# A change to a kernel

A Trainium2 kernel in raw Bass. Each change is traced through the code before it is run; then its result is given, and at the end why.

## The inputs

From the reference program:

~~~python
D_MODEL = 2048
BATCH = 1
SEQ = 256
DEPTH = 2
N_A_LAYERS = DEPTH // 2
N_B_LAYERS = DEPTH - N_A_LAYERS
RWKV_HEAD = 64
RWKV_HEADS = D_MODEL // RWKV_HEAD
D_DECAY_LORA = max(32, int(round(1.8 * D_MODEL ** 0.5 / 32)) * 32)
D_AAA_LORA = max(32, int(round(1.8 * D_MODEL ** 0.5 / 32)) * 32)
D_GATE_LORA = max(32, int(round(0.6 * D_MODEL ** 0.8 / 32)) * 32)
GN_EPS = 64e-5
MOBA_HEAD_DIM = 128
MOBA_HEADS = D_MODEL // MOBA_HEAD_DIM
MOBA_BLOCK = 256
MOBA_TOPK = 3
MOBA_Q_CHUNK = 32
NEG = -1e30
D_FF = ((8 * D_MODEL // 3 + 255) // 256) * 256
ALPHA = (2 * DEPTH) ** 0.25
BETA = (8 * DEPTH) ** -0.25
LN_EPS = 1e-5
kernel_name = "yoco_rwkv7_moba_deepnorm"
_drawn_inputs = setup_inputs
def setup_inputs(seed: int = 0) -> dict:
    key = jax.random.key(seed)
    ks = iter(jax.random.split(key, 40))
    f32 = jnp.float32
    D, F, H, N = D_MODEL, D_FF, RWKV_HEADS, RWKV_HEAD
    A, Bn = N_A_LAYERS, N_B_LAYERS
    HD = MOBA_HEADS * MOBA_HEAD_DIM
    def dense(shape, fan_in, scale=1.0):
        return jax.random.normal(next(ks), shape, f32) * (scale * fan_in ** -0.5)
    def noise(shape, s):
        return jax.random.normal(next(ks), shape, f32) * s
    ratio = jnp.arange(D, dtype=f32) / (D - 1)
    w0_base = -6.0 + 5.0 * ratio ** 0.85 + 0.5
    return {
        "x": jax.random.normal(next(ks), (BATCH, SEQ, D), f32),
        "a_mix": jax.random.uniform(next(ks), (A, 6, D), f32, 0.1, 0.9),
        "a_w_r": dense((A, D, D), D),
        "a_w_k": dense((A, D, D), D),
        "a_w_v": dense((A, D, D), D),
        "a_w_o": dense((A, D, D), D, BETA),
        "a_w0": w0_base[None, :] + noise((A, D), 0.1),
        "a_w1": dense((A, D, D_DECAY_LORA), D, 0.1),
        "a_w2": dense((A, D_DECAY_LORA, D), D_DECAY_LORA, 0.1),
        "a_a0": noise((A, D), 0.1),
        "a_a1": dense((A, D, D_AAA_LORA), D, 0.1),
        "a_a2": dense((A, D_AAA_LORA, D), D_AAA_LORA, 0.1),
        "a_g1": dense((A, D, D_GATE_LORA), D),
        "a_g2": dense((A, D_GATE_LORA, D), D_GATE_LORA),
        "a_k_k": 0.85 + noise((A, D), 0.02),
        "a_k_a": 1.0 + noise((A, D), 0.02),
        "a_r_k": -0.04 + noise((A, H, N), 0.02),
        "a_lnx_w": 1.0 + noise((A, D), 0.02),
        "a_lnx_b": noise((A, D), 0.02),
        "kv_w_k": dense((D, HD), D),
        "kv_w_v": dense((D, HD), D),
        "b_w_q": dense((Bn, D, HD), D),
        "b_w_o": dense((Bn, HD, D), HD, BETA),
        "ffn_w_gate": dense((DEPTH, D, F), D),
        "ffn_w_up": dense((DEPTH, D, F), D),
        "ffn_w_down": dense((DEPTH, F, D), F, BETA),
        "ln1_w": 1.0 + noise((DEPTH, D), 0.02),
        "ln1_b": noise((DEPTH, D), 0.02),
        "ln2_w": 1.0 + noise((DEPTH, D), 0.02),
        "ln2_b": noise((DEPTH, D), 0.02),
    }
def setup_inputs(seed=0):
    import zlib
    import numpy as np
    out = dict(_drawn_inputs(seed))
    spreads = {}
    factors = {'a_w1': 8.0,
     'a_w2': 8.0,
     'a_a0': 5.771,
     'a_a1': 8.0,
     'a_a2': 8.0,
     'a_k_k': 8.0,
     'a_k_a': 8.0,
     'a_r_k': 7.811,
     'a_lnx_w': 8.0,
     'a_lnx_b': 8.0}
    for name, (base, spread) in spreads.items():
        noise = np.random.default_rng([zlib.crc32(name.encode()), seed]).standard_normal(out[name].shape)
        drawn = base * np.exp(spread * noise) if base else spread * noise
        out[name] = __import__('jax').numpy.asarray(drawn.astype(out[name].dtype))
    for name, factor in factors.items():
        out[name] = (out[name] * factor).astype(out[name].dtype)
    return out
~~~

## The kernel

This version passes the check below. Parts that the changes do not touch are left out, as marked.

~~~python
from contextlib import ExitStack
import numpy as np
import concourse.bass as bass
from concourse import mybir
F32 = mybir.dt.float32
F32R = mybir.dt.float32r
ALU = mybir.AluOpType
ACT = mybir.ActivationFunctionType
AX = mybir.AxisListType
P = 128
D = 2048
T = 256
TT = T // P
KT = D // P
# ... lines 15 to 19 left out
KC = 2
# ... lines 21 to 23 left out
FK = 4
FU = FK * 2
# ... lines 26 to 97 left out
class Count:
    def __init__(self, sem):
        self.sem, self.base, self.n = sem, 0, 0
    def up(self, ins):
        ins.then_inc(self.sem, 1)
# ... lines 103 to 112 left out
def trunk(nc, x, rows, rwkv_rows, lora, w, consts, ln_rows, y):
    with ExitStack() as ctx:
        def sem(name):
            return ctx.enter_context(nc.semaphore(name))
# ... lines 117 to 143 left out
            big = sb("big", [P, 124 * 256], stack=early)
# ... lines 145 to 155 left out
        KB = 256
# ... lines 157 to 163 left out
        KN_ = carve(big, 56 * KB, TT, D)
        A_ = carve(big, 72 * KB, TT, D)
        xT = carve(big, 88 * KB, KT, T + 1)
        V_ = carve(big, 88 * KB, TT, D)
        xxT = carve(big, 104 * KB + KB // 2, KT, T)
        LK = big[:, 16 * KB:96 * KB].rearrange("p (n x) -> p n x", n=2)
        rowsn = carve(big, 121 * KB, P)
        rowsl = carve(big, 122 * KB, P)
        xn = K_
        w1 = carve(big, 56 * KB, KT, LR)
        a1 = carve(big, 62 * KB, KT, LR)
        g1 = carve(big, 40 * KB, KT, LG)
        w2 = carve(big, 0, D)
        a2 = carve(big, 8 * KB, D)
        places = {"a2t": [a2t, 0, 28 * KB], "rec2": [rec2, 0, 8192]}
        def tmp(place, *shape):
            n = int(np.prod(shape))
            p = places[place]
            p[1] += n
            assert p[1] <= p[2], place
            return carve(p[0], p[1] - n, *shape)
        masks = carve(big, 121 * KB, C_CAP - C_TI)
        def mask(at, *shape):
            return carve(masks, at - C_TI, *shape)
        tri_i, ind, eye64 = mask(C_TI, P), mask(C_IND, 2), mask(C_I64, CHUNK)
        mask_lv, mask_ar = mask(C_LM, LEVELS, CHUNK), mask(C_AR, 2 * CHUNK)
        G = [tmp(place, 8 * 4 * CHUNK).rearrange("p (l x t n h c) -> p l x t n h c", l=2, x=2, t=TT, n=2, h=2) for place in ("rec2", "a2t")]
        RI = [tmp(place, 2, 4, 3, CHUNK) for place in ("rec2", "a2t")]
        XT = [tmp(place, 2, 4 * CHUNK) for place in ("rec2", "a2t")]
        X, Z, XS = tmp("rec2", 2, 4 * CHUNK), tmp("rec2", 2, 4 * CHUNK), tmp("rec2", 4 * CHUNK)
        BK = tmp("rec2", 2, 2, TT, P)
        UHW = tmp("a2t", 2, 4, 2, CHUNK)
        MQ = tmp("a2t", 2, 3, P)
        S = tmp("a2t", 2, 3, CHUNK)
        PC = carve(pad_ring, 0, 3, 2, 4)
        y_sq = carve(big, 32 * KB, TT, 2 * P)
        parb, parw = carve(a2t, 28 * KB, 2, 2 * P), carve(a2t, 30 * KB, 2, 2 * P)
        g2p = [tmp("rec2", 2, 2 * P) for _ in range(3)]
        E = carve(big, 36 * KB, 2, TT, 2 * P)
        BH = (A_, K_)
        rk = carve(big, 32 * KB, NB)
        ntmp = carve(big, 36 * KB, TT, NB)
        zf = carve(big, 104 * KB + KB // 2, WHOLE * KC, T)
        rawf = raw[:].rearrange("p s k n -> p s (k n)").rearrange("p s (k n) -> p s k n", k=FK)
        H = carve(common, 0, TT, D)
        Zn = carve(common, 16 * KB, TT, D)
        hF = carve(a2t, KT * T, KT, T)
        gtmp = carve(common, 32 * KB, TT, NB)
        wb = carve(big, 40 * KB, 2, D)
        wb_last = carve(a2t, 0, 2, D)
        Kn = carve(big, 40 * KB, TT, D)
        Vn = carve(big, 56 * KB, TT, D)
        Qn = carve(big, 72 * KB, TT, D)
        okept = carve(big, 88 * KB, KEPT, 2, T)
        QKT = [carve(big, (100 + 4 * n) * KB, 2, 4 * P) for n in range(2)]
        Sm = [carve(big, (108 + 3 * n) * KB, 2, 3 * P) for n in range(2)]
        PT = [carve(big, (114 + 3 * n) * KB, 2, 3 * P) for n in range(2)]
        cap = carve(big, 120 * KB, 3 * P)
        raw_landed = [sem(f"raw_landed{s}") for s in range(RING)]
        hi_done, split_done, chunk_used = sem("hi_done"), sem("split_done"), sem("chunk_used")
        bank_free = [sem("bank_free0"), sem("bank_free1")]
# ... lines 225 to 232 stand in the diff
        dve_step = sem("dve_step")
        masks_in, h0_in, wb_in, cap_in = (sem(n) for n in ("masks_in", "h0_in", "wb_in", "cap_in"))
        cum_made, cum_read, decay_done, nat_done = (sem(n) for n in ("cum_made", "cum_read", "decay_done", "nat_done"))
        ix_set, iz_made, iz_set, ixt_made, ixt_set, first_set, moved = (
            sem(n) for n in ("ix_set", "iz_made", "iz_set", "ixt_made", "ixt_set", "first_set", "moved"))
        y_centred, y_squared = sem("y_centred"), sem("y_squared")
        names = ("tr_made arT_set bkT_set g_made g_set av_made av_set uhw_made uhw_set "
                 "post_made s_made s_set y_made y_set")
        lq = [{n: sem(f"lane{s}_{n}") for n in names.split()} for s in range(2)]
        zz_done, idle_set, y_normed, pool_step = (sem(n) for n in ("zz_done", "idle_set", "y_normed", "pool_step"))
        parb_in, parw_in = ([sem(f"{n}{s}") for s in range(2)] for n in ("parb_in", "parw_in"))
        g2_in = [sem(f"g2_in{s}") for s in range(3)]
        bonus_set, last_z = sem("bonus_set"), sem("last_z")
        npar_in, rk_in, sq_asked, sq_done = (sem(n) for n in ("npar_in", "rk_in", "sq_asked", "sq_done"))
        fill_landed = [sem(f"fill_landed{s}") for s in range(RING)]
        fill_used, fill_copied = sem("fill_used"), sem("fill_copied")
        ix_turned, xt_kept = sem("ix_turned"), sem("xt_kept")
        nk_done = sem("nk_done")
        gate_made, gate_kept = sem("gate_made"), sem("gate_kept")
        z_tr, z_tr_done = sem("z_tr"), sem("z_tr_done")
        zt_kept, zhi_done, w_used = sem("zt_kept"), sem("zhi_done"), sem("w_used")
        tile_done = sem("tile_done")
        xhat_done, ln_tr, ln_aff, ln_hi, h_done = (sem(n) for n in ("xhat_done", "ln_tr", "ln_aff", "ln_hi", "h_done"))
        h_tr, hhi_done, hlo_done = (sem(n) for n in ("h_tr", "hhi_done", "hlo_done"))
        qk_tr, qkt_set, s_made, nm_set, p_set, p_normed, pt_made, pt_set, o_made, o_kept, ohi_set, olo_set, s_read = (
            sem(n) for n in ("qk_tr", "qkt_set", "s_made", "nm_set", "p_set", "p_normed", "pt_made", "pt_set", "o_made", "o_kept", "ohi_set", "olo_set", "s_read"))
        y_out = sem("y_out")
        block = ctx.enter_context(nc.Block())
        @block.sync
        def _(sp):
            def chunk(c, s, src):
                if not isinstance(c, int) or c >= RING:
                    sp.wait_ge(split_done, c - (RING - 1))
                sp.dma_start(raw[:, s], src.rearrange("(k p) n -> p k n", p=P)).then_inc(raw_landed[s], 16)
            def stream(c0, mats, kt, col):
                for n, m in enumerate(mats):
                    for j in range(kt // KC):
                        c = n * (kt // KC) + j
                        chunk(c0 + c, c % RING, m[j * KC * P:(j + 1) * KC * P, col])
            def stream_first(c0, m):
                for ch in range(CJ):
                    if RING <= ch < RING + PLAIN:
                        sp.wait_ge(chunk_used, c0 + ch - RING + 1)
                    chunk(c0 + ch, ch % RING, m[ch * KC * P:(ch + 1) * KC * P, 0:NB])
            def blocks(c0, mats, kt, n, n0=0):
                per = len(mats) * kt // KC
                if per % RING:
                    with sp.Fori(0, n // 2) as i:
                        for b in range(2):
                            for j in range(kt // KC):
                                c = b * (kt // KC) + j
                                chunk(i * (2 * per) + (c0 + c), c % RING,
                                      mats[0][j * KC * P:(j + 1) * KC * P, bass.ds(i * (2 * NB) + (n0 + b) * NB, NB)])
                else:
                    with sp.Fori(0, n) as i:
                        stream(i * per + c0, mats, kt, bass.ds(i * NB + n0 * NB, NB))
            xv = x[0].rearrange("(t p) d -> p t d", p=P)
            for b in range(NJ):
                cs = slice(b * NB, (b + 1) * NB)
                sp.dma_start(xn[:, :, cs], xv[:, :, cs]).then_inc(x_in[b], 16)
            sp.wait_ge(wa1_in[1], 16)
            stream(0, [w["k"]], KT, slice(0, NB))
            for b in range(1, NJ):
                stream(b * CJ, [w["k"]], KT, slice(b * NB, (b + 1) * NB))
            blocks(PH["proj"][0] + NJ * CJ, [w["r"]], KT, NJ)
            blocks(PH["proj"][0] + 2 * NJ * CJ, [w["v"]], KT, SOLID)
            def load_g2(g):
                if g >= 3:
                    sp.wait_ge(gate_made, g - 2)
                sp.dma_start(g2p[g % 3], lora["g2"][:, g * 2 * P:(g + 1) * 2 * P].rearrange("(k p) n -> p k n", p=P)).then_inc(g2_in[g % 3], 16)
            for n in range(LATE * KT // FK):
                if n == RING:
                    sp.wait_ge(chunk_used, PH["wo"][0])
                    for g in range(3):
                        load_g2(g)
                s, ch = n % RING, n % (KT // FK)
                cs = slice((EARLY + n // (KT // FK)) * 2 * P, (EARLY + n // (KT // FK) + 1) * 2 * P)
                if n < RING:
                    sp.wait_ge(split_done, PH["wo"][0] - RING + n + 1)
                else:
                    sp.wait_ge(fill_used, n - RING + 1)
                sp.dma_start(rawf[:, s], w["v"][ch * FK * P:(ch + 1) * FK * P, cs].rearrange("(k p) n -> p k n", p=P)).then_inc(fill_landed[s], 16)
            for g in range(3, GROUPS):
                load_g2(g)
            for g in range(WHOLE):
                sp.wait_ge(fill_used, LATE * KT // FK - RING + g + 1)
                sp.dma_start(raw[:, g], w["o"][g * KC * P:(g + 1) * KC * P, 0:NB].rearrange("(k p) n -> p k n", p=P)).then_inc(fill_landed[g], 16)
            for e, (b, ch) in enumerate(ZOUT):
                if e < RING:
                    sp.wait_ge(w_used, e + 1)
                chunk(PH["wo"][0] + e, e % RING, w["o"][ch * KC * P:(ch + 1) * KC * P, b * NB:(b + 1) * NB])
            blocks(PH["wo"][0] + len(ZOUT), [w["o"]], KT, NJ - 2, 2)
            stream_first(PH["up0"][0], w["gate"][0])
            stream(PH["up0"][0] + CJ, [w["up"][0]], KT, slice(0, NB))
            blocks(PH["up0"][0] + 2 * CJ, [w["gate"][0], w["up"][0]], KT, FB - 1, 1)
            blocks(PH["down0"][0], [w["down"][0]], FT, NJ)
            stream_first(PH["kvq"][0], w["kv_k"])
            blocks(PH["kvq"][0] + CJ, [w["kv_k"]], KT, NJ - 1, 1)
            for n, m in enumerate(("kv_v", "q")):
                blocks(PH["kvq"][0] + (n + 1) * NJ * CJ, [w[m]], KT, NJ)
            for e, (b, ch) in enumerate(OUT):
                chunk(PH["ao"][0] + e, e % RING, w["ao"][ch * KC * P:(ch + 1) * KC * P, b * NB:(b + 1) * NB])
            blocks(PH["ao"][0] + 2 * CJ, [w["ao"]], KT, NJ - 2, 2)
            stream_first(PH["up1"][0], w["gate"][1])
            stream(PH["up1"][0] + CJ, [w["up"][1]], KT, slice(0, NB))
            blocks(PH["up1"][0] + 2 * CJ, [w["gate"][1], w["up"][1]], KT, FB - 1, 1)
            blocks(PH["down1"][0], [w["down"][1]], FT, NJ)
            yv = y[0].rearrange("(t p) d -> p t d", p=P)
            for t in range(TT):
                for b in range(NJ):
                    cs = slice(b * NB, (b + 1) * NB)
                    sp.wait_ge(h_done, 3 * TT + t * NJ + b + 1)
                    sp.dma_start(yv[:, t, cs], H[:, t, cs]).then_inc(y_out, 16)
            sp.wait_ge(y_out, 16 * TT * NJ)
        @block.gpsimd
        def _(pool):
            xv = x[0].rearrange("(t p) d -> p t d", p=P)
            nc.gpsimd.memset(idle[:], 0.0).then_inc(idle_set, 1)
            pool.wait_ge(idle_set, 1)
            def wait_aside(k, ready, value):
                pool.wait_ge(ready, value)
                nc.gpsimd.tensor_tensor(idle[:, k:k + 1], idle[:, 0:1], idle[:, 0:1], ALU.mult)
            nc.gpsimd.dma_start(ident[:], consts[:, C_ID:C_ID + P]).then_inc(id_in, 16)
            nc.gpsimd.dma_start(rowsn[0:6 * KT], rows).then_inc(rows_in, 16)
            nc.gpsimd.dma_start(rowsl, ln_rows.rearrange("a b n (k p) -> (a b n k) p", p=P)).then_inc(rows_in, 16)
            pool.wait_ge(x_in[1], 16)
# ... lines 359 to 364 stand in the diff
                nc.gpsimd.dma_start(dst[LR:LR + 1], lora[bias]).then_inc(wa2_in, 16)
            pool.wait_ge(rows_made, 2)
            nc.gpsimd.dma_start(masks, consts[:, C_TI:C_CAP]).then_inc(masks_in, 16)
            pool.wait_ge(lora1_made, 3)
            nc.gpsimd.dma_start(R_, rwkv_rows[0:2].partition_broadcast(P)).then_inc(npar_in, 16)
            pool.wait_ge(lora2_made, 2 * NJ)
            for n in range(NJ):
                if n:
                    pool.wait_ge(nk_done, n)
                nc.gpsimd.dma_start(rk, rwkv_rows[2, n * NB:(n + 1) * NB].partition_broadcast(P)).then_inc(rk_in, 16)
            def load_row(dst, row, g, landed):
                nc.gpsimd.dma_start(dst[:, g % 2], rwkv_rows[row, g * 2 * P:(g + 1) * 2 * P].partition_broadcast(P)).then_inc(landed[g % 2], 16)
            def load_b(g):
                if g >= 2:
                    pool.wait_ge(bonus_set, g - 1)
                load_row(parb, 4, g, parb_in)
            def load_w(g):
                if g >= 2:
                    pool.wait_ge(zz_done, g - 1)
                load_row(parw, 3, g, parw_in)
            pstep = Count(pool_step)
            def then(k, ins):
                pstep.up(ins)
                wait_aside(k, pool_step, pstep.now())
            def naturals(g):
                cs = slice(g * 2 * P, (g + 1) * 2 * P)
                Pi, Pn, Pe = E[:, 0], E[:, 1], L_[:, :, cs]
                pool.wait_ge(decay_done, g + 1)
                then(5, nc.gpsimd.tensor_tensor(Pe, Pe, Pi, ALU.mult))
                nc.gpsimd.tensor_tensor(KN_[:, :, cs], KN_[:, :, cs], Pe, ALU.mult)
                nc.gpsimd.tensor_tensor(R_[:, :, cs], R_[:, :, cs], Pi, ALU.mult)
                for m in BH:
                    last = nc.gpsimd.tensor_tensor(m[:, :, cs], m[:, :, cs], Pn, ALU.mult)
                last.then_inc(nat_done, 1)
            def across(v):
                return v.unsqueeze(1).broadcast_to([P, TT, 2 * P])
            def bonus(g):
                cs = slice(g * 2 * P, (g + 1) * 2 * P)
                def heads(m):
                    return m[:, :, cs].rearrange("p t (h i) -> p t h i", i=HD)
                pool.wait_ge(lq[0]["uhw_made"], g + 1)
                wait_aside(1, lq[1]["uhw_made"], g + 1)
                pool.wait_ge(parb_in[g % 2], 16 * (g // 2 + 1))
                then(2, nc.gpsimd.tensor_tensor(heads(KN_), heads(V_), bsum[:, :, g * 4:(g + 1) * 4].unsqueeze(3).broadcast_to([P, TT, 4, HD]), ALU.mult))
                nc.gpsimd.tensor_tensor(KN_[:, :, cs], KN_[:, :, cs], across(parb[:, g % 2]), ALU.add).then_inc(bonus_set, 1)
            def finish(g):
                yv, vv, gv = (m[:, :, g * 2 * P:(g + 1) * 2 * P] for m in (R_, KN_, L_))
                pool.wait_ge(parw_in[g % 2], 16 * (g // 2 + 1))
                wait_aside(3, gate_kept, g + 1)
                pool.wait_ge(y_normed, g + 1)
                then(4, nc.gpsimd.tensor_tensor(yv, yv, across(parw[:, g % 2]), ALU.mult))
                then(5, nc.gpsimd.tensor_tensor(yv, yv, vv, ALU.add))
                nc.gpsimd.tensor_tensor(yv, yv, gv, ALU.mult).then_inc(zz_done, 1)
            naturals(0)
            pool.wait_ge(chunk_used, PH["wo"][0])
            for g in range(2):
                load_b(g)
                load_w(g)
            for g in range(1, GROUPS):
                naturals(g)
                if g in (4, 5):
# ... lines 426 to 452 left out
        def half(n):
            return slice(n * CHUNK, (n + 1) * CHUNK)
        @block.tensor
        def _(pe):
            mm, tr = nc.tensor.matmul, nc.tensor.transpose
            def chunk(c, ch, parity, kt, hi, lo):
                s = (ch + (CF * parity if kt == FT else 0)) % RING
                pe.wait_ge(split_done, c + (ch + 1))
                for k2 in range(KC):
                    k = ch * KC + k2
                    for t in range(TT):
                        o, tok = ps[:, 2 * parity + t, :], slice(t * P, (t + 1) * P)
                        mm(o, hi[:, k, tok], whi[:, s, k2, :], start=(k == 0), stop=False)
                        mm(o, hi[:, k, tok], wlo[:, s, k2, :], start=False, stop=False)
                        last = mm(o, lo[:, k, tok], whi[:, s, k2, :], start=False, stop=(k == kt - 1))
                last.then_inc(chunk_used, 1)
            def job(c, u, parity, kt, hi, lo):
                pe.wait_ge(bank_free[parity], u + 1)
                for ch in range(kt // KC):
                    chunk(c, ch, parity, kt, hi, lo)
            def last_job(c, u, kt, hi, lo):
                per = kt // KC
                pe.wait_ge(bank_free[1], u + 1)
                for ch in range(per - RING):
                    chunk(c, ch, 1, kt, hi, lo)
                for t in range(TT):
                    tok = slice(t * P, (t + 1) * P)
                    for ch in range(per - RING, per):
                        s = (ch + (CF if kt == FT else 0)) % RING
                        if t == 0:
                            pe.wait_ge(split_done, c + ch + 1)
                        for k2 in range(KC):
                            k = ch * KC + k2
                            mm(ps[:, 2 + t, :], hi[:, k, tok], whi[:, s, k2, :], start=False, stop=False)
                            mm(ps[:, 2 + t, :], hi[:, k, tok], wlo[:, s, k2, :], start=False, stop=False)
                            last = mm(ps[:, 2 + t, :], lo[:, k, tok], whi[:, s, k2, :], start=False, stop=(k == kt - 1))
                        if t == 1:
                            last.then_inc(chunk_used, 1)
                    if t == 0:
                        last.then_inc(tile_done, 1)
            def last_two(c, j, kt, hi, lo):
                job(c, j // 2, 0, kt, hi, lo)
                last_job(c + kt // KC, j // 2, kt, hi, lo)
            def first_job(c, u, ready, ready0):
                pe.wait_ge(bank_free[0], u + 1)
                for ch in range(CJ):
                    pe.wait_ge(ready, ready0 + ch + 1)
                    chunk(c, ch, 0, KT, ahi, alo)
            def jobs(c0, j0, n, kt, hi, lo):
                per = kt // KC
                with pe.Fori(0, n // 2) as i:
                    for b in range(2):
                        job(i * (2 * per) + (c0 + b * per), i + j0 // 2, b, kt, hi, lo)
            pe.wait_ge(id_in, 16)
            pe.wait_ge(rows_in, 32)
            tr(ps[:, 0, 0:6 * KT], rowsn[0:6 * KT], ident[0:6 * KT, 0:6 * KT]).then_inc(rows_made, 1)
            tr(ps[:, 2, 0:P], rowsl, ident[:]).then_inc(rows_made, 1)
            for g in range(KT // KC):
                pe.wait_ge(x_in[g * KC * P // NB], 16)
                if g >= 4:
                    pe.wait_ge(xt_copied, g - 3)
                for k2 in range(KC):
                    for t in range(TT):
                        k = g * KC + k2
                        last = tr(ps[:, 4 + g % 4, k2 * T + t * P:k2 * T + (t + 1) * P], xn[:, t, k * P:(k + 1) * P], ident[:])
                last.then_inc(xt_made, 1)
            pe.wait_ge(xt_copied, KT // KC)
            for n, (m, buf) in enumerate(((w1, L_), (a1, A_))):
# ... lines 521 to 527 stand in the diff
            mx = L_.rearrange("p t (k n) -> p (t k) n", n=T)
            for k in range(KT):
                pe.wait_ge(lmix_done, 2 * KT + k + 1)
                for m in range(2):
                    last = mm(ps[:, 6 + m, 0:T], g1[:, k, m * P:(m + 1) * P], mx[:, k, :], start=(k == 0), stop=(k == KT - 1))
# ... lines 533 to 540 stand in the diff
                for t in range(TT):
                    last = mm(ps[:, 4 + 2 * (n % 2) + t, :], h[0:LR + 1, t * P:(t + 1) * P],
                              m[0:LR + 1, (n % NJ) * NB:(n % NJ + 1) * NB], start=True, stop=True)
                last.then_inc(lora2_made, 1)
            A_of, B_of = (lambda a: ps[:, 4 + 2 * a]), (lambda a: ps[:, 5 + 2 * a])
            def at(g, a, h):
                return (4 * g + 2 * a + h) * HD
            def columns(g, a, h):
                return slice(at(g, a, h), at(g, a, h) + HD)
            def decays(g):
                cs = slice(g * 2 * P, (g + 1) * 2 * P)
                for a in range(2):
                    if g:
                        pe.wait_ge(lq[a]["av_set"], g)
                mm(ps[:, 4], tri_i, L_[:, :, cs], start=True, stop=True)
                for a in range(2):
                    for t in range(TT):
                        last = mm(ps[:, 6, 4 * a + 2 * t:4 * a + 2 * t + 2], L_[:, t, (2 * g + a) * P:(2 * g + a + 1) * P], ind, start=True, stop=True)
                last.then_inc(cum_made, 1)
            def transposes_of(g):
                for a, q in enumerate(lq):
                    if a == 0:
                        pe.wait_ge(nat_done, g + 1)
                    if g > 1:
                        pe.wait_ge(q["y_set"], g - 1)
                    pairs = slice((2 * g + a) * P, (2 * g + a + 1) * P)
                    arT = A_of(a).rearrange("p (n u t c) -> p n t u c", n=2, u=2, t=TT)
                    bkT = B_of(a).rearrange("p (n t c) -> p n t c", n=2, t=TT)
                    for t in range(TT):
                        tr(arT[:, 0, t], KN_[:, t, pairs], ident[:])
                        tr(arT[:, 1, t], R_[:, t, pairs], ident[:])
                    for n in range(2):
                        for t in range(TT):
                            last = tr(bkT[:, n, t], BH[n][:, t, pairs], ident[:])
                    last.then_inc(q["tr_made"], 1)
            def products(g, a):
                q = lq[a]
                pe.wait_ge(q["arT_set"], g + 1)
                pe.wait_ge(q["bkT_set"], g + 1)
                for x in range(2):
                    for t in range(TT):
                        for u in range(2):
                            for h in range(2):
                                last = mm(ps[half(u), 4 + 2 * a + h, (x * TT + t) * P:(x * TT + t + 1) * P], BK[half(h), a, x, t, half(u)],
                                          RI[g % 2][half(h), a, 2 * u + t, 0:2], start=True, stop=True)
                last.then_inc(q["g_made"], 1)
            def each(place):
                for j in range(4):
                    for u in range(2):
                        last = place(j, j // TT, j % TT, half(u))
                return last
            def value_part(g, a):
                q = lq[a]
                if g >= EARLY:
                    pe.wait_ge(fill_copied, g - EARLY + 1)
                pe.wait_ge(q["g_set"], g + 1)
                each(lambda j, h, t, u: mm(A_of(a)[u, half(j)], G[g % 2][u, a, 1, t, 0, h], V_[u, t, columns(g, a, h)],
                                           start=True, stop=True)).then_inc(q["av_made"], 1)
            def quarters(place):
                for j in range(4):
                    for a in range(2):
# ... lines 602 to 689 left out
            def fill(n):
                for _ in range(n):
# ... lines 692 to 704 left out
                    else:
                        k, t = i // TT, i % TT
                        ch = ((g - EARLY) * KT + k) // FK
# ... lines 708 to 710 left out
                        last = mm(ps[:, 3, t * T:(t + 1) * T], xxT[:, k, t * P:(t + 1) * P], rawf[:, s, k % FK],
# ... lines 712 to 726 left out
            def out_parts(n):
                for _ in range(n):
                    g, k2, t = part[0] // 4, part[0] // 2 % 2, part[0] % 2
                    if part[0] % 4 == 0:
                        pe.wait_ge(fill_landed[g], 16 * (LATE * KT // FK // RING + 1))
# ... lines 732 to 837 left out
            def z_chunk(e):
# ... lines 839 to 843 left out
                for k2 in range(KC):
                    k = ch * KC + k2
                    for t in range(TT):
                        o, tok, s = ps[:, 2 * b + t, :], slice(t * P, (t + 1) * P), e % RING
# ... lines 848 to 856 left out
            def normed_job(n, name):
# ... lines 858 to 866 left out
                def plain(t, ch):
                    tok = slice(t * P, (t + 1) * P)
# ... lines 869 to 920 left out
            def heads_tr(i):
# ... lines 922 to 924 left out
                for h in range(2):
                    hs = slice((2 * i + h) * P, (2 * i + h + 1) * P)
# ... lines 927 to 946 left out
            def heads_out(i):
# ... lines 948 to 953 left out
                for h in range(2):
                    hs = slice((2 * i + h) * P, (2 * i + h + 1) * P)
# ... lines 956 to 958 left out
            def out_chunk(e):
# ... lines 960 to 964 left out
                for k2 in range(KC):
                    k = ch * KC + k2
                    for t in range(TT):
                        o, tok, s = ps[:, 2 * b + t, :], slice(t * P, (t + 1) * P), e % RING
# ... lines 969 to 1008 left out
        def _(act):
# ... lines 1010 to 1017 left out
            act.wait_ge(rows_made, 2)
            nc.scalar.copy(mixT[:], ps[:, 0, 0:6 * KT]).then_inc(bank_free[0], 1)
            nc.scalar.copy(lnT[:], ps[:, 2, 0:P]).then_inc(bank_free[1], 1)
            for g in range(KT // KC):
                act.wait_ge(xt_made, g + 1)
                nc.scalar.copy(xT[:, g * KC:(g + 1) * KC, 1:T + 1], ps[:, 4 + g % 4, :].rearrange("p (k t) -> p k t", k=KC)).then_inc(xt_copied, 1)
            split_hi(0, 0, RING)
            def operand_hi(n, g):
                act.wait_ge(mix_done, n * (KT // KC) + g + 1)
                nc.scalar.copy(ahi[:, g * KC:(g + 1) * KC], xxT[:, g * KC:(g + 1) * KC] if n == 2 else mtmp[:, g % 2]).then_inc(mixhi_done, 1)
            act.wait_ge(lora1_made, 1)
            A(hw[0:LR], ps[0:LR, 4, 0:T], ACT.Tanh).then_inc(lora1_copied, 1)
            act.wait_ge(lora1_made, 2)
            nc.scalar.copy(ha[0:LR], ps[0:LR, 5, 0:T]).then_inc(lora1_copied, 1)
# ... lines 1032 to 1034 left out
            for m in range(2):
                A(hg[:, m], ps[:, 6 + m, 0:T], ACT.Sigmoid).then_inc(lora1_copied, 1)
# ... lines 1037 to 1048 left out
            def decays(g):
# ... lines 1050 to 1057 left out
                cs = slice(g * 2 * P, (g + 1) * 2 * P)
# ... lines 1059 to 1114 left out
            def keep(g):
                act.wait_ge(fill_used, (g - EARLY + 1) * (KT // FK))
# ... lines 1117 to 1195 left out
            def z_hi(g, src):
                k = slice(g * KC, (g + 1) * KC)
# ... lines 1198 to 1237 left out
            def ffn(layer):
# ... lines 1239 to 1259 left out
                hidden_hi(u0 + FB - 1, slice((FB - 1) * 4, FB * 4))
# ... lines 1261 to 1292 left out
                act.wait_ge(chunk_used, min(PH["ao"][0], PH["ao"][0] - CJ + i + 1))
                nc.scalar.copy(ahi[:, 2 * i:2 * i + 2], ps[:, 6:8, 0:T]).then_inc(ohi_set, 1)
            def hand_over(i):
                act.wait_ge(chunk_used, PH["ao"][0] - CJ + i + 1)
                nc.scalar.copy(ahi[:, 2 * i:2 * i + 2], okept[:, i]).then_inc(ohi_set, 1)
            A(nsmall[:, 0:1], rstd[:, 0:1], ACT.Exp)
            split_hi(q0 + RING, 0, CJ)
            keep_q(0)
            for p in range(STEPS):
                ahead = q0 + CJ + 4 * p + RING
                if p == 2 or p == 4 or p == 6:
                    keep_q(p // 2)
                split_hi(ahead, 0, 1)
                if p == 5:
                    hand_over(0)
                split_hi(ahead + 1, 0, 1)
                if p:
                    keep_pt(p - 1)
                if p == 5:
                    hand_over(1)
                split_hi(ahead + 2, 0, 1)
                if p == 5:
                    hand_over(2)
                probs(p)
                split_hi(ahead + 3, 0, 1)
                if p == 5:
                    hand_over(3)
                if p:
                    keep_out(p - 1)
            c = PH["ao"][0] + 8 + RING
            split_hi(c, 0, 2)
            keep_pt(STEPS - 1)
            split_hi(c + 2, 0, 1)
            keep_out(STEPS - 1)
            split_hi(c + 3, 0, NJ * CJ - 8 - RING - 3)
            norm_affine(2, PH["up1"][0])
            ffn(1)
        @block.vector
        def _(dve):
            V = nc.vector
            step = Count(dve_step)
            def then(ins):
                step.up(ins)
                dve.wait_ge(dve_step, step.now())
            def rsqrt_seed(dst, src, t):
                I32 = mybir.dt.int32
                then(V.tensor_scalar(t.bitcast(I32), src.bitcast(I32), 1, None, ALU.logical_shift_right))
                then(V.tensor_scalar(dst.bitcast(I32), t.bitcast(I32), -1.0, float(0x5F3759DF), ALU.mult, ALU.add))
            def newton(dst, src, t):
                then(V.tensor_tensor(t, dst, dst, ALU.mult))
                then(V.scalar_tensor_tensor(out=t, in0=t, scalar=-0.5, in1=src, op0=ALU.mult, op1=ALU.mult))
                then(V.scalar_tensor_tensor(out=dst, in0=t, scalar=1.5, in1=dst, op0=ALU.add, op1=ALU.mult))
            def rsqrt(dst, src, t):
                rsqrt_seed(dst, src, t)
                for _ in range(3):
                    newton(dst, src, t)
            def split_lo(c, n, s0=0):
                for ch in range(n):
                    s = (s0 + ch) % RING
                    dve.wait_ge(hi_done, c + (ch + 1))
                    V.tensor_tensor(wlo[:, s], raw[:, s], whi[:, s].bitcast(F32), ALU.subtract).then_inc(split_done, 1)
# ... lines 1354 to 1364 stand in the diff
                                              op0=ALU.mult, op1=ALU.add)
            for n, (m, buf) in enumerate(((1, L_), (4, A_), (5, L_))):
                mx = buf.rearrange("p t (k n) -> p (t k) n", n=T)
# ... lines 1368 to 1373 stand in the diff
                if n:
                    dve.wait_ge(chunk_used, n * NJ * CJ - CJ + g + 1)
                if n < 2 and (g >= 2 or n):
                    dve.wait_ge(act_ready, n * (KT // KC) + g - 1)
                for k2 in range(KC):
                    k = g * KC + k2
                    ins = mixed(xxT[:, k] if n == 2 else mtmp[:, g % 2, k2], m, k)
                ins.then_inc(mix_done, 1)
            def tail(n, g):
                dve.wait_ge(mixhi_done, n * (KT // KC) + g + 1)
                V.tensor_tensor(alo[:, g * KC:(g + 1) * KC], xxT[:, g * KC:(g + 1) * KC] if n == 2 else mtmp[:, g % 2],
                                ahi[:, g * KC:(g + 1) * KC].bitcast(F32), ALU.subtract).then_inc(act_ready, 1)
            def normalise(n, part):
                cs = slice(n * NB, (n + 1) * NB)
                kn, b_, k_ = (m[:, :, cs] for m in (KN_, A_, K_))
                k_k, k_a = (bcast_row(R_[:, j, cs]) for j in range(2))
                nr = [nsmall[:, 16 * j:16 * (j + 1)] for j in range(3)]
                def by_head(m, v, op):
                    for t in range(TT):
                        last = V.tensor_tensor(m[:, t].rearrange("p (h i) -> p h i", i=HD), m[:, t].rearrange("p (h i) -> p h i", i=HD),
                                               v[:, 8 * t:8 * (t + 1)].unsqueeze(2).broadcast_to([P, 8, HD]), op)
                    return last
                if part == 0:
                    dve.wait_ge(bank_free[n % 2], 2 + n // 2)
                    if n == 0:
                        dve.wait_ge(npar_in, 16)
                    V.tensor_tensor(kn, k_, k_k, ALU.mult).then_inc(sq_asked, 1)
                elif part == 1:
                    dve.wait_ge(sq_done, n + 1)
                    for t in range(TT):
                        last = V.tensor_reduce(nr[0][:, 8 * t:8 * (t + 1)], ntmp[:, t].rearrange("p (h i) -> p h i", i=HD), AX.X, ALU.add)
                    then(last)
                    then(V.tensor_scalar(nr[0], nr[0], 1e-24, None, ALU.max))
                    rsqrt(nr[1], nr[0], nr[2])
                    then(V.tensor_scalar(nr[1], nr[1], -1.0, None, ALU.mult))
                elif part == 2:
                    then(V.scalar_tensor_tensor(out=ntmp, in0=b_, scalar=1.0, in1=k_a, op0=ALU.subtract, op1=ALU.mult))
                    then(V.scalar_tensor_tensor(out=k_, in0=ntmp, scalar=1.0, in1=k_, op0=ALU.add, op1=ALU.mult))
                else:
                    then(by_head(kn, nr[1], ALU.mult))
                    then(V.scalar_tensor_tensor(out=b_, in0=kn, scalar=-1.0, in1=b_, op0=ALU.mult, op1=ALU.mult))
            def bonus(n):
                cs = slice(n * NB, (n + 1) * NB)
                dve.wait_ge(bank_free[n % 2], 4 + n // 2)
                dve.wait_ge(rk_in, 16 * (n + 1))
                then(V.tensor_tensor(ntmp, K_[:, :, cs], bcast_row(rk), ALU.mult))
                then(V.tensor_tensor(ntmp, ntmp, R_[:, :, cs], ALU.mult))
                for t in range(TT):
                    last = V.tensor_reduce(bsum[:, t, n * 8:(n + 1) * 8], ntmp[:, t].rearrange("p (h i) -> p h i", i=HD), AX.X, ALU.add)
                last.then_inc(nk_done, 1)
            def bcast_row(v):
                return v.unsqueeze(1).broadcast_to([P, TT, v.shape[-1]])
            def quiet(c0, n, kt=KT):
                per = kt // KC
                with dve.Fori(0, n // 2) as i:
                    split_lo(i * (2 * per) + (c0 + RING), 2 * per)
            def splits(c0, b, asides, n=4):
                for part in range(n):
                    split_lo(c0 + b * CJ + RING + 2 * part, 2, 2 * part % RING)
                    if part < len(asides):
                        asides[part]()
# ... lines 1435 to 1505 left out
            def group_norm(i, part):
                cs = slice(i * 2 * P, (i + 1) * 2 * P)
# ... lines 1508 to 1517 left out
                elif part == 1:
                    V.tensor_tensor(heads(yv), heads(yv), per_head(gsm[:, 1]), ALU.subtract).then_inc(y_centred, 1)
                elif part == 2:
# ... lines 1521 to 1523 left out
                elif part == 3:
                    rsqrt_seed(gsm[:, 3], gsm[:, 2], gsm[:, 4])
                    newton(gsm[:, 3], gsm[:, 2], gsm[:, 4])
                elif part == 4:
# ... lines 1528 to 1581 left out
            def z_lo(g, src):
                k = slice(g * KC, (g + 1) * KC)
                dve.wait_ge(zhi_done, ZMADE[g])
                V.tensor_tensor(alo[:, k], src, ahi[:, k].bitcast(F32), ALU.subtract).then_inc(z_tr_done, 1)
# ... lines 1586 to 1613 left out
            def residual(c0, kt, n):
# ... lines 1615 to 1623 left out
                for b in range(NJ):
                    for ch in range(at, ends[b]):
                        s = ch % RING
                        dve.wait_ge(hi_done, ch + 1)
                        V.tensor_tensor(wlo[:, s], raw[:, s], whi[:, s].bitcast(F32), ALU.subtract).then_inc(split_done, 1)
# ... lines 1629 to 1634 left out
                    cs = slice(b * NB, (b + 1) * NB)
# ... lines 1636 to 1640 left out
            def last_block(c0, kt, n, t):
                c_next = c0 + NJ * kt // KC - (WHOLE if n == 0 else 0)
                cs = slice((NJ - 1) * NB, NJ * NB)
# ... lines 1644 to 1650 left out
                elif t == 0:
# ... lines 1652 to 1669 left out
            def centred(t, b):
                cs = slice(b * NB, (b + 1) * NB)
                V.tensor_scalar(Zn[:, t, cs], Zn[:, t, cs], mv[:, t, 0:1], rstd[:, t:t + 1], ALU.subtract, ALU.mult).then_inc(xhat_done, 1)
            def split_act(n, g):
                dve.wait_ge(ln_aff, (n * TT + 1) * NJ + g // 2 + 1)
                k = slice(g * KC, (g + 1) * KC)
                then(V.tensor_copy(ahi[:, k], hF[:, k]))
                V.tensor_tensor(alo[:, k], hF[:, k], ahi[:, k].bitcast(F32), ALU.subtract).then_inc(ln_hi, 1)
# ... lines 1678 to 1706 left out
            def ffn(layer):
# ... lines 1708 to 1713 left out
                def hidden_lo(i, f0):
                    dve.wait_ge(hhi_done, i + 1)
                    V.tensor_tensor(hTlo[:, f0, :], ps[:, 4:6, :].rearrange("p a (k t) -> p (a k) t", k=2),
                                    hThi[:, f0, :].bitcast(F32), ALU.subtract).then_inc(hlo_done, 1)
# ... lines 1718 to 1726 left out
                hidden_lo(u0 + FB - 1, slice((FB - 1) * 4, FB * 4))
# ... lines 1728 to 1759 left out
            def out_lo(i):
                dve.wait_ge(ohi_set, i + 1)
                V.tensor_tensor(alo[:, 2 * i:2 * i + 2], okept[:, i] if i < KEPT else ps[:, 6:8, 0:T],
                                ahi[:, 2 * i:2 * i + 2].bitcast(F32), ALU.subtract).then_inc(olo_set, 1)
# ... lines 1764 to 1793 left out
            for t in range(TT):
                last_block(PH["down1"][0], FT, 3, t)
                for b in range(NJ):
                    cs = slice(b * NB, (b + 1) * NB)
                    V.scalar_tensor_tensor(out=Zn[:, t, cs], in0=Zn[:, t, cs], scalar=mv[:, t, 0:1], in1=wb_last[:, 0, cs],
                                           op0=ALU.subtract, op1=ALU.mult).then_inc(xhat_done, 1)
                for b in range(NJ):
                    cs = slice(b * NB, (b + 1) * NB)
# ... lines 1802 to 1828 left out
~~~

## The check

Each version is built for the chip and then run in the instruction-level simulator with its race detector on. The run must end, and the outputs must be finite and agree with the reference within bounds. A version can fail by a data race, a semaphore race, a deadlock, NaN or inf, wrong values, a read of memory that it has not written, or a refusal by the build. The simulator fills memory that was never written with NaN and refuses most reads of bytes that still belong to an earlier tile.

## Change 1, to the kernel above

~~~diff
--- before.py
+++ after.py
@@ -225,8 +225,8 @@
         x_in = [sem(f"x_in{b}") for b in range(NJ)]
         rows_in, g1_in, wa2_in, id_in = (sem(n) for n in ("rows_in", "g1_in", "wa2_in", "id_in"))
         wa1_in = [sem("w1_in"), sem("a1_in")]
-        xt_made, xt_copied, xx_done, rows_made = (
-            sem(n) for n in ("xt_made", "xt_copied", "xx_done", "rows_made"))
+        xt_made, xt_copied, xx_done, xx_aside, rows_made = (
+            sem(n) for n in ("xt_made", "xt_copied", "xx_done", "xx_aside", "rows_made"))
         lmix_done, lora1_made, lora1_copied, ones_set, lora2_made, lora2_copied = (
             sem(n) for n in ("lmix_done", "lora1_made", "lora1_copied", "ones_set", "lora2_made", "lora2_copied"))
         mix_done, mixhi_done, act_ready = sem("mix_done"), sem("mixhi_done"), sem("act_ready")
@@ -359,6 +359,11 @@
             nc.gpsimd.dma_start(w1, lora["w1"].rearrange("(k p) n -> p k n", p=P)).then_inc(wa1_in[0], 16)
             nc.gpsimd.dma_start(a1, lora["a1"].rearrange("(k p) n -> p k n", p=P)).then_inc(wa1_in[1], 16)
             nc.gpsimd.dma_start(g1, lora["g1"].rearrange("(k p) n -> p k n", p=P)).then_inc(g1_in, 16)
+            pool.wait_ge(dve_step, 1)
+            for g in range(1, KT // KC, 2):
+                k = slice(g * KC, (g + 1) * KC)
+                pool.wait_ge(xt_copied, g + 1)
+                nc.gpsimd.tensor_tensor(xxT[:, k], xT[:, k, 0:T], xT[:, k, 1:T + 1], ALU.subtract).then_inc(xx_aside, 1)
             pool.wait_ge(xt_made, KT // KC)
             for dst, m, bias in ((w2, "w2", "w0"), (a2, "a2", "a0")):
                 nc.gpsimd.dma_start(dst[0:LR], lora[m]).then_inc(wa2_in, 16)
@@ -521,7 +526,8 @@
                 pe.wait_ge(wa1_in[n], 16)
                 mx = buf.rearrange("p t (k n) -> p (t k) n", n=T)
                 for k in range(KT):
-                    pe.wait_ge(lmix_done, n * KT + k + 1)
+                    if k % FK == 0:
+                        pe.wait_ge(lmix_done, n * KT + k + FK)
                     last = mm(ps[0:LR, 4 + n, 0:T], m[:, k, :], mx[:, k, :], start=(k == 0), stop=(k == KT - 1))
                 last.then_inc(lora1_made, 1)
             pe.wait_ge(g1_in, 16)
@@ -533,8 +539,9 @@
             last.then_inc(lora1_made, 1)
             pe.wait_ge(wa2_in, 64)
             pe.wait_ge(ones_set, 2)
-            pe.wait_ge(lora1_copied, 4)
             for n in range(2 * NJ):
+                if n < 2:
+                    pe.wait_ge(lora1_copied, 2 + 2 * n)
                 if n >= 2:
                     pe.wait_ge(lora2_copied, n - 1)
                 h, m = ((hw, w2), (ha, a2))[n // NJ]
@@ -1354,11 +1361,6 @@
             then(V.memset(xT[:, :, 0:1], 0.0))
             V.memset(hw[LR:LR + 1], 1.0).then_inc(ones_set, 1)
             V.memset(ha[LR:LR + 1], 1.0).then_inc(ones_set, 1)
-            for g in range(KT // KC):
-                dve.wait_ge(xt_copied, g + 1)
-                k = slice(g * KC, (g + 1) * KC)
-                V.tensor_tensor(xxT[:, k], xT[:, k, 0:T], xT[:, k, 1:T + 1], ALU.subtract).then_inc(xx_done, 1)
-            dve.wait_ge(xx_done, KT // KC)
             dve.wait_ge(bank_free[0], 1)
             def mixed(out, m, k):
                 return V.scalar_tensor_tensor(out=out, in0=xxT[:, k], scalar=mixT[:, m * KT + k:m * KT + k + 1], in1=xT[:, k, 1:T + 1],
@@ -1368,6 +1370,12 @@
                 if n == 2:
                     dve.wait_ge(lora1_made, 1)
                 for k in range(KT):
+                    if n == 0 and k % (2 * KC) == 0:
+                        dve.wait_ge(xt_copied, k // KC + 1)
+                        V.tensor_tensor(xxT[:, k:k + KC], xT[:, k:k + KC, 0:T], xT[:, k:k + KC, 1:T + 1], ALU.subtract).then_inc(xx_done, 1)
+                        dve.wait_ge(xx_done, k // (2 * KC) + 1)
+                    elif n == 0 and k % KC == 0:
+                        dve.wait_ge(xx_aside, k // (2 * KC) + 1)
                     mixed(mx[:, k], m, k).then_inc(lmix_done, 1)
             split_lo(0, RING)
             def mix(n, m, g):
~~~

### Trace

1. Hunks in order.
 - Semaphores: `xx_aside` is added beside `xx_done`.
 - Pool: after the w1, a1 and g1 loads, `pool.wait_ge(dve_step, 1)`, then four subtracts for odd g, reading `xT`, writing `xxT`, incrementing `xx_aside`.
 - PE, first lora stage: the wait on `lmix_done` goes from per k to every fourth k (PSUM banks 4 and 5).
 - PE, second lora stage: `lora1_copied` 4 before the loop becomes 2 for n=0 and 4 for n=1 (banks 4 to 7).
 - DVE: the eight-trip `xxT` loop and `wait_ge(xx_done, 8)` go.
 - DVE, mix loop: for n=0, even groups are subtracted in place of use; odd groups wait on `xx_aside`.

2. Constants: KT=16, KC=2, so 8 groups; T=256; FK=4. LR is max(32, round(81.5/32)*32) = 96. The Pool loop `range(1, 8, 2)` gives g=1,3,5,7, covering k 2-3, 6-7, 10-11, 14-15. The DVE branch `k % 4 == 0` gives k=0,4,8,12, covering 0-1, 4-5, 8-9, 12-13. Together all 16 planes are written once each, with no overlap between the two engines.

3. Is column 0 of `xT` zero before Pool reads it? The writer is `then(V.memset(xT[:, :, 0:1], 0.0))`. Only function definitions stand above it in the DVE block, so this is the first `then`, and its completion takes `dve_step` to 1. Later increments come only from the same queue, each after a wait on the previous one, so no other increment can be the one that first meets 1. Pool's wait of 1 is exactly the memset. The body of `Count.now` is left out, but the increment itself is printed: `ins.then_inc(self.sem, 1)`.

4. Are columns 1 to 256 there? ACT does `nc.scalar.copy(xT[:, g*KC:(g+1)*KC, 1:T+1], ...).then_inc(xt_copied, 1)` in order of g. Pool waits g+1: 2, 4, 6, 8 for g=1,3,5,7. DVE waits k//KC+1: 1, 3, 5, 7 for groups 0, 2, 4, 6. Each wait names its own group's copy. ACT keeps writing later groups meanwhile, but those are other planes of `xT`.

5. DVE reads after the subtract. At k=0 `xx_done` reaches 1 and the wait is 0//4+1=1; at k=4 it is 2; at k=8, 3; at k=12, 4. This same-engine read-after-write has its semaphore, which the Trainium skill's Vector engine page says is needed. For k=1 and k=5 the plane was written by the same two-plane instruction.

6. Odd groups. At k=2 the wait is `xx_aside` 2//4+1=1, at k=6 it is 2, at k=10 3, at k=14 4. Pool's increments come in order g=1,3,5,7, so these match. `mixed` also reads `xT[:, k, 1:T+1]` of the odd group: does DVE know ACT's copy is done? DVE has waited only for `xt_copied` 1 at k=2, but Pool waited for 2 before the subtract whose completion gave `xx_aside` 1. The order ACT, Pool, DVE covers it. At k=14 it is `xt_copied` 8 through `xx_aside` 4. The removed `xx_done` 8 is thus replaced group by group.

7. `mixed` needs `mixT`. `dve.wait_ge(bank_free[0], 1)` still stands before the loop, and that increment is on ACT's copy of `mixT`.

8. Earlier writes to `L_`: previously DVE wrote `L_` only after all `xt_copied`, hence after every transpose out of `xn`. Now `mx[:, 0]` is written with PE still reading `xn`, which is `K_`. Could they share bytes? The offsets of `K_` and `L_` are left out, but both must hold full values together later: `naturals` reads `L_[:, :, cs]` as Pe and multiplies `BH = (A_, K_)`. `w2` and `a2` at 0 to 16 KB load only after `xt_made` 8, which fits `xn` there, and `LK` starting at 16 KB fits `L_` there. w1 and a1 lie at 56-68 KB and g1 at 40-56 KB. No overlap shows.

9. Does Pool's write to `xxT` hit something live? `xxT` runs 104.5 to 120.5 KB; `rowsn` starts at 121 and `xT` ends at 104 KB plus 64 bytes. It is clear. Later overwriting of `xT` by `V_`, and the in-place n=2 mix into `xxT`, follow DVE's use, which follows `xx_aside` 4, so Pool's reads are behind them too.

10. Pool legality: fp32 SBUF operands, all on partitions 0-127, no PSUM. Each core reads its own partitions; the inputs came from ACT and DVE, with waits. The neighbours are DMA starts into other buffers.

11. Deadlock question. Pool now waits for `xt_copied` 8 before w2 and a2. `xt_copied` needs PE's transposes, which need `id_in`, `rows_in` and `x_in`, issued before Pool's new block or by SP. ACT reaches the copies before `split_hi`. SP's weight stream waits on `wa1_in[1]`, whose DMA is issued ahead of the new block. DVE's memset needs nothing. `masks` and `R_` loads come later in Pool but depend on nothing circular: PE's first lora stage needs w1, a1, g1 only. No cycle.

12. PE, first stage: n=0 waits 4, 8, 12, 16; n=1 waits 20, 24, 28, 32. DVE produces 16 per n without waiting on PE until n=2, where it waits `lora1_made` 1; PE gives that after `lmix_done` 16. The coarser waits are at least as strong as before for k, k+1, k+2, k+3. The g1 loop still waits 33 to 48.

13. Second stage. ACT's increments run: `hw` from bank 4 (1), `ha` from bank 5 (2), two `hg` copies from banks 6 and 7 (3, 4), one queue in order. For n=0 PE writes banks 4 and 5 after count 2, both released, and reads `hw`, written at 1. Banks 6 and 7, which ACT may still read, are other banks, so no PSUM collision. For n=1 it writes banks 6 and 7 after count 4. For n=4 onward it reads `ha`, set at 2. Trips n>=2 reuse banks after `lora2_copied` n-1: n=2 waits 1, as before.

14. Could draining n=0 earlier overwrite `L_` too soon? The g1 matmuls that read `L_` precede the n=0 matmuls on PE, and the Trainium skill's TensorE page states that matmuls complete in program order, so `lora2_made` 1 lies behind them. The drain's own lines are left out.

15. Other waits on `xx_done`: its total falls from 8 to 4. The only printed wait on it was DVE's removed one; no printed line needs 8. One extra semaphore in the printed declarations stays within the limit.

16. Weighing: no fault found. The riskiest new access is DVE's `mixed` at k=2 reading Pool-written `xxT` and ACT-written `xT`; `dve.wait_ge(xx_aside, k // (2 * KC) + 1)`, behind Pool's `wait_ge(xt_copied, g + 1)`, closes it. The remaining doubt lies in omitted lines: buffer offsets, the drain and any unseen wait on `xx_done`. The forecast is a pass.

Verdict before the run: it passes the check (chance of passing: 91 in 100).

### Result

The version passed the check. It also gave the right result on a Trainium2 chip.

## Why change 1 passed

A near version failed with a data race:

~~~text
RaceCondition: Single-core race (core 0)
READ(big) without proper synchronization with prior op WRITE(big) which is DVE instruction #1, but this READ is only synchronized with DVE instructions through #0.
Prior Instruction I-14366 : DVE Memset out=[dt.float32@big_set+22528:[[31744, 128], [257, 16]]] mode=Const constant=0  update:S[dve_step]++1
Current Instruction I-1804 :  PL TensorTensor wait:S[xt_copied]>=2 out=[dt.float32@big_set+27264:[[31744, 128], [1, 512]]] in=[dt.float32@big_set+23042:[[31744, 128], [257, 2], [1, 256]], dt.float32@big_set+23043:[[31744, 128], [257, 2], [1, 256]]] op=AluOpType.subtract  update:S[xx_aside]++1
~~~

From that version to this one:

~~~diff
--- before.py
+++ after.py
@@ -360,4 +360,5 @@
             nc.gpsimd.dma_start(a1, lora["a1"].rearrange("(k p) n -> p k n", p=P)).then_inc(wa1_in[1], 16)
             nc.gpsimd.dma_start(g1, lora["g1"].rearrange("(k p) n -> p k n", p=P)).then_inc(g1_in, 16)
+            pool.wait_ge(dve_step, 1)
             for g in range(1, KT // KC, 2):
                 k = slice(g * KC, (g + 1) * KC)
~~~

The change moves half of the `xxT` subtracts to Pool, whose input `xT[:, k, 0:T]` includes column 0. That column is written by DVE, in `then(V.memset(xT[:, :, 0:1], 0.0))`, while columns 1 to 256 come from ACT. Before the change DVE did both the memset and the subtracts, and `then` made DVE wait on its own memset. On Pool, `pool.wait_ge(xt_copied, g + 1)` orders only ACT's copies. The line that keeps the new read right is `pool.wait_ge(dve_step, 1)`: the memset is the first printed instruction counted on `dve_step`, so 1 means that it has completed.

The near version differs by that line alone. Its message names the pair: the prior I-14366, a DVE Memset at `big_set+22528` with pattern `[257, 16]`, updating `dve_step`; and I-1804, the Pool TensorTensor that waits only for `xt_copied` 2. Its first input starts at 23042 = 22528 + 2·257, column 0 of plane 2, which is g=1. It is "only synchronized with DVE instructions through #0", while the memset is #1.

The other direction is held by `dve.wait_ge(xx_aside, k // (2 * KC) + 1)`: 1, 2, 3, 4 at k=2, 6, 10, 14, against Pool's four ordered increments. It also carries ACT's copies of the odd groups to DVE.

The trace in hindsight. The forecast was right. Step 3 decided it: it tied Pool's read of column 0 to the memset and to `dve_step` 1, which is the pair the near version's message names. Steps 5 and 6 closed the in-place waits. Step 16 ranked "DVE's `mixed` at k=2" as riskiest; that access is closed by its quoted lines, but the near run broke at Pool's column 0 read instead. Step 9 says "`xT` ends at 104 KB plus 64 bytes". With KB = 256 elements, `xT` ends at 22528 + 16·257 = 26640 elements, which is 104 KB plus 16 elements, 64 bytes; so the figure holds. Step 8 inferred the places of `K_` and `L_`, and steps 14 and 15 rested on left-out drain and wait lines; the pass settles these for the simulator.

To carry over. When a subtract moves from the engine that also zeroed its border column to another engine, list every writer of the bytes read, border included, and check that the new engine waits for each one; the wait for the main copies does not cover the border memset.
